# A change to a kernel

A Trainium2 kernel in raw Bass. Each change is traced through the code before it is run; then its result is given, and at the end why.

## The inputs

From the reference program:

~~~python
D_MODEL = 1024
BATCH = 1
SEQ = 1024
DEPTH = 1
DEC_BATCH = 8
DEC_SEQ = 4
PAST_LEN = 4096
PAGE_SIZE = 128
POOL_WINDOWS = (2, 4, 8, 16)
N_POOL_GROUPS = len(POOL_WINDOWS)
POOL_WIDTH = D_MODEL // 2
POOL_GROUP = POOL_WIDTH // N_POOL_GROUPS
POOL_HIST = max(POOL_WINDOWS) - 1
ATTN_GROUPS = ((128, 1), (512, 4), (2048, 16))
N_ATTN_GROUPS = len(ATTN_GROUPS)
HEAD_DIM = 64
HEADS_PER_GROUP = D_MODEL // 256
GROUP_WIDTH = HEADS_PER_GROUP * HEAD_DIM
ROPE_THETA = 10000.0
QB = 128
D_FF = 11 * D_MODEL // 4
CONV_W = 3
RMS_EPS = 1e-6
GATE_OFF = POOL_WIDTH + 3 * N_ATTN_GROUPS * GROUP_WIDTH
IN_WIDTH = GATE_OFF + 2 * D_MODEL
kernel_name = 'hybrid_pool_dilated_attn_convffn_step'
_drawn_inputs = setup_inputs
def setup_inputs(seed: int = 0) -> dict:
    key = jax.random.key(seed)
    ks = iter(jax.random.split(key, 32))
    def nrm(shape, scale):
        return scale * jax.random.normal(next(ks), shape, jnp.float32)
    wb = [min(w, PAST_LEN) for w, _ in ATTN_GROUPS]
    kvs = (DEPTH, DEC_BATCH)
    hd = (HEADS_PER_GROUP, HEAD_DIM)
    return {
        'x_prompt': nrm((BATCH, SEQ, D_MODEL), 1.0),
        'x_sample': nrm((DEC_BATCH, DEC_SEQ, D_MODEL), 1.0),
        'state_pool': nrm((DEPTH, DEC_BATCH, POOL_HIST, POOL_WIDTH), 1.0),
        'cache_k_w128': nrm(kvs + (wb[0],) + hd, 1.0),
        'cache_v_w128': nrm(kvs + (wb[0],) + hd, 1.0),
        'cache_k_w512': nrm(kvs + (wb[1],) + hd, 1.0),
        'cache_v_w512': nrm(kvs + (wb[1],) + hd, 1.0),
        'cache_k_w2048': nrm(kvs + (wb[2],) + hd, 1.0),
        'cache_v_w2048': nrm(kvs + (wb[2],) + hd, 1.0),
        'state_ffn_conv': nrm((DEPTH, DEC_BATCH, CONV_W - 1, 2 * D_FF), 1.0),
        'norm_mix_pre': 1.0 + nrm((DEPTH, D_MODEL), 0.05),
        'norm_mix_post': 1.0 + nrm((DEPTH, D_MODEL), 0.05),
        'norm_ffn_pre': 1.0 + nrm((DEPTH, D_MODEL), 0.05),
        'norm_ffn_post': 1.0 + nrm((DEPTH, D_MODEL), 0.05),
        'w_in': nrm((DEPTH, D_MODEL, IN_WIDTH), D_MODEL ** -0.5),
        'b_gate': nrm((DEPTH, 2 * D_MODEL), 0.1),
        'pool_w': nrm((DEPTH, N_POOL_GROUPS, POOL_GROUP, POOL_GROUP), POOL_GROUP ** -0.5),
        'pool_scale': 1.0 + nrm((DEPTH, POOL_WIDTH), 0.1),
        'w_branch_pool': nrm((DEPTH, POOL_WIDTH, D_MODEL), POOL_WIDTH ** -0.5),
        'w_branch_attn': nrm((DEPTH, GROUP_WIDTH, D_MODEL), GROUP_WIDTH ** -0.5),
        'w_out': nrm((DEPTH, D_MODEL, D_MODEL), D_MODEL ** -0.5),
        'ffn_w_up': nrm((DEPTH, D_MODEL, 2 * D_FF), D_MODEL ** -0.5),
        'ffn_conv_w': nrm((DEPTH, CONV_W, 2 * D_FF), CONV_W ** -0.5),
        'ffn_conv_b': nrm((DEPTH, 2 * D_FF), 0.02),
        'ffn_w_down': nrm((DEPTH, D_FF, D_MODEL), D_FF ** -0.5),
    }
def setup_inputs(seed=0):
    import zlib
    import numpy as np
    out = dict(_drawn_inputs(seed))
    spreads = {}
    factors = {'ffn_conv_b': 3.542}
    for name, (base, spread) in spreads.items():
        noise = np.random.default_rng([zlib.crc32(name.encode()), seed]).standard_normal(out[name].shape)
        drawn = base * np.exp(spread * noise) if base else spread * noise
        out[name] = __import__('jax').numpy.asarray(drawn.astype(out[name].dtype))
    for name, factor in factors.items():
        out[name] = (out[name] * factor).astype(out[name].dtype)
    return out
~~~

## The kernel

This version passes the check below. Parts that the changes do not touch are left out, as marked.

~~~python
from contextlib import ExitStack
import numpy as np
import concourse.bass as bass
from concourse import mybir
F32 = mybir.dt.float32
F32R = mybir.dt.float32r
ALU = mybir.AluOpType
ACT = mybir.ActivationFunctionType
AX_X = mybir.AxisListType.X
P = 128
D = 1024
KC = D // P
TP = 1024
NB, NT = 8, 4
TS = NB * NT
T = TP + TS
PAST = 4096
NH, DH = 4, 64
GW = NH * DH
WINDOWS = ((128, 1), (512, 4), (2048, 16))
NG = len(WINDOWS)
# ... lines 22 to 53 left out
    rows = np.stack([first_token(g, u) + STRIDE[g] * np.arange(P) for g in range(NG) for u in range(NU)]
                    + [np.tile(np.arange(TP, T), P // TS)])
# ... lines 56 to 69 left out
def build(nc, io):
    ctx = ExitStack()
    with ctx:
# ... lines 73 to 75 left out
        def at(offset):
            place = [base + offset]
            def sb(name, shape, dt=F32):
                t = nc.alloc_sbuf_tensor_at(name, shape, dt, offset=place[0])
                place[0] += -(-4 * int(np.prod(shape[1:])) // 64) * 64
                assert place[0] <= nc.sbuf_usable_end, name
                return t
            sb.end = lambda: place[0] - base
            return sb
        sb = at(0)
        ident = sb("ident", [P, P])
# ... lines 87 to 95 left out
        pss = sb("pss", [P, 2, NTILE])
        prms = sb("prms", [P, 2, NTILE])
# ... lines 98 to 106 stand in the diff
        sden = sb("sden", [P, 1])
        srd = sb("srd", [P, 1])
        assert sb.end() == PNAT + 4 * D
        TW = sb.end()
# ... lines 111 to 114 left out
        hT_hi = sb("hT_hi", [P, KC, T], F32R)
        hT_lo = sb("hT_lo", [P, KC, T], F32R)
        V = sb.end()
        sb = at(TW)
# ... lines 119 to 122 left out
        sb = at(V)
        xnat = sb("xnat", [P, NTILE, D])
        X_END = sb.end()
        sb = at(V)
# ... lines 127 to 132 left out
        sb = at(X_END)
# ... lines 134 to 140 left out
        sb = at(W_END)
# ... lines 142 to 145 left out
        assert sb.end() <= ROPE
        Y = X_END
        sb = at(Y)
        poolT_hi = sb("poolT_hi", [P, 4, T], F32R)
        poolT_lo = sb("poolT_lo", [P, 4, T], F32R)
# ... lines 151 to 157 stand in the diff
        snew = sb("snew", [P, NT, 2, DH])
        smp = [at(SAT_END)("smp0", [P, HK, 2 * TS], F32R), sb("smp1", [P, HK, 2 * TS], F32R)]
        assert QKV_END <= Z
        sb, sb_ = at(PNAT), at(SPT)
        vnat = [sb(f"vnat{s}", [P, GW]) for s in range(3)] + [sb_("vnat3", [P, GW])]
        assert sb.end() <= SAT_END and sb_.end() <= SPT_END
        sb = at(Z)
# ... lines 165 to 174 left out
        sb = at(PM)
        gb = sb("gb", [P, D])
        junk = sb("junk", [P, D])
        NK = NG * P + NT + 2
        sb = at(Z)
        S_ = sb("S_", [P, NK])
        P_ = sb("P_", [P, NK])
        sq = sb("sq", [P, NT + 2, DH])
        sb = at(Y)
# ... lines 184 to 189 left out
        sb = at(V)
# ... lines 191 to 202 left out
        sb = at(V)
        sg = sb("sg", [P, T])
        ct = sb("ct", [P, NG, OW])
        vt = [sb(f"vt{g}", [P, 1 if g == 0 else NT, GW]) for g in range(NG)]
        cnum = sb("cnum", [P, NG, GW])
        an = sb("an", [P, NTILE - 1, GW])
        cmx = sb("cmx", [P, NH])
        cd = sb("cd", [P, NG, NH])
# ... lines 211 to 216 stand in the diff
        attnT_lo = sb("attnT_lo", [P, 2, T], F32R)
        wo_stage = [sb(f"wo_stage{k}", [P, D]) for k in range(4)]
        assert sb.end() <= Y
        BA_STAGE = Y + 2 * 4 * T
        wo_stage += [at(o)(f"wo_stage{4 + i}", [P, D]) for i, o in enumerate((BA_STAGE, BA_STAGE + 4 * D, TW, TW + 4 * D))]
        sb = at(HT)
# ... lines 223 to 229 left out
        sb = at(Z + 4 * KC * T)
# ... lines 231 to 237 left out
        sb = at(HT)
# ... lines 239 to 262 left out
        sb = at(XB + 3 * 4 * D)
# ... lines 264 to 267 left out
        sb = at(Z + 4 * KC * T)
# ... lines 269 to 273 left out
        for i, sb in ((2, at(Y)), (3, at(Z))):
# ... lines 275 to 281 left out
        sb, sb_ = at(Y + 4 * HK * T), at(Z + 4 * HK * T)
# ... lines 283 to 289 left out
        PS = ctx.enter_context(nc.psum_tensor("PS", [P, 8, 512], F32))
# ... lines 291 to 293 left out
        ats = nc.dram_tensor("ats", (TS * NH, DH), F32, kind="Internal").ap()
# ... lines 295 to 340 left out
        pool_set = sem("pool_set")
# ... lines 342 to 395 left out
        p_nat = sem("p_nat")
        sig_done = sem("sig_done")
# ... lines 398 to 409 left out
        c_turned = sem("c_turned")
        c_hi = sem("c_hi")
        c_lo = sem("c_lo")
        s_rows_in = sem("s_rows_in")
        sk_in = [sem(f"sk_in{s}") for s in range(2)]
        s_prod = sem("s_prod")
        s_sum = sem("s_sum")
        s_turned = sem("s_turned")
        s_step = sem("s_step")
        s_negm = sem("s_negm")
        s_exp = sem("s_exp")
        s_pT_out = sem("s_pT_out")
        sv_in = [sem(f"sv_in{g}") for g in range(NG)]
        s_pv = sem("s_pv")
        s_oT = sem("s_oT")
        ats_out = sem("ats_out")
# ... lines 426 to 453 left out
        f_free = sem("f_free")
        y_ready = sem("y_ready")
# ... lines 456 to 461 stand in the diff
        t_sums, TS0 = a_pT_hi, 2 * NU
        wq_in = ((tw_in[0], tw_in[1]), (sk_in[0], sk_in[1]))
        WQ0 = (16 * 14, 16 * NB * NG)
        PAIR_GP, PAIR_GA, PAIR_UP = 2, 10, 14
        NPAIR = PAIR_UP + FC
        N_STATE = 2 * NG + 1 + NB
        N_CACHE = 2 * NG * NB + 1
        block = ctx.enter_context(nc.Block())
        @block.sync
        def _(sp):
# ... lines 472 to 475 left out
            def load_xr(n):
# ... lines 477 to 480 left out
                else:
                    sp.dma_start(xr[0][0:OWN, :], xp[LAST:TP]).then_inc(xr_in[0], 16)
# ... lines 483 to 579 left out
            def load_rows(n):
                for g in range(NG):
                    sp.wait_ge(s_pv, n * NG + (g + 1))
                    sp.dma_start(vt[g][:, 0, :] if g == 0 else vt[g][:, :, :], cached(1, g, n)).then_inc(sv_in[g], 16)
                sp.wait_ge(c_done, n + 1)
                sp.dma_start(ct[:, :, :], os_[:, bass.ds(n * P, P), :].rearrange("g p c -> p g c")).then_inc(ct_in, 16)
# ... lines 586 to 590 left out
            sp.wait_ge(p_nat, 1)
# ... lines 592 to 598 left out
                    c0 = GATE + D + (2 * i + a) * P
                    load_tw(2 * (PAIR_GA + i) + a, a, w_in[:, :, c0:c0 + P], KC)
# ... lines 601 to 614 stand in the diff
                if k >= 6:
                    sp.wait_ge(tw_lo_done, 2 * PAIR_UP + k - 6 + 1)
# ... lines 617 to 635 left out
            def load_history(f):
                sp.wait_ge(chist_t, f)
                sp.dma_start(chist[0:2 * NB, :, :], ch[:, bass.ds(f, 1)].rearrange("r o a p -> r (o a) p")).then_inc(chist_in, 16)
# ... lines 639 to 641 left out
            for i, n in enumerate(ORDER):
                t0, rows = tile_of(n)
                sp.wait_ge(o_x2, i + 1 + 2)
                sp.dma_start(x2s[t0:t0 + rows, :], xb[i % 4][0:rows, :]).then_inc(x2_out, 16)
                sp.wait_ge(x2_out, 16 * (i + 1) + U0)
# ... lines 647 to 653 stand in the diff
            with sp.Fori(0, NB) as b:
                for a, name in ((0, "k"), (1, "v")):
                    load_up(b * 2 + (a + 1))
                    load_history(b * 2 + (a + 1))
                    for g, (w, _) in enumerate(WINDOWS):
                        shift(outs[name, g, "s"][bass.ds(b, 1), 0:w - NT, :], caches[g][a][bass.ds(b, 1), NT:w, :])
# ... lines 660 to 690 left out
            for q in range(NWD, len(DOWN)):
                load_down(q)
                if q == 8:
# ... lines 694 to 698 left out
                    sp.dma_start(xnat[0:TS, 8, :], x2s[TP:T, :]).then_inc(x_in[2], 16)
# ... lines 700 to 715 left out
        def _(pool):
# ... lines 717 to 749 left out
            def sample_product(g, b):
# ... lines 751 to 753 left out
                pool.tensor_tensor(qb[n % 2][:, :, :], k, qb[n % 2][:, :, :], ALU.mult).then_inc(s_prod, 1)
# ... lines 755 to 774 left out
            for g, (w, _) in enumerate(WINDOWS):
                for a, name in ((1, "k"), (2, "v")):
                    state(outs[name, g, "s"][:, w - NT:w, :],
                          zs[g, :, a * GW:(a + 1) * GW].rearrange("(b t) c -> b t c", t=NT))
            pool.wait_ge(p_nat, 1)
# ... lines 780 to 787 stand in the diff
                pool.wait_ge(wq_in[1][0], f * 16 + (WQ0[1] + 16))
                pool.wait_ge(wq_in[1][1], f * 16 + (WQ0[1] + 16))
                pool.tensor_tensor(ws_sum[0][:, :, :], x21, x22, ALU.add).then_inc(w_sum, 1)
                pool.wait_ge(wq_in[0][0], f * 16 + (WQ0[0] + 16))
                pool.wait_ge(w_sum, f * 4 + (U0 + 1))
                pool.tensor_tensor(ws_sum[1][:, :, :], ws_sum[0][:, :, :], x11, ALU.subtract).then_inc(w_sum, 1)
                pool.tensor_tensor(ws_sum[2][:, :, :], x11, x21, ALU.subtract).then_inc(w_sum, 1)
# ... lines 795 to 797 left out
                pool.tensor_tensor(ws_sum[3][:, :, :], x12, ws_sum[1][:, :, :], ALU.subtract).then_inc(w_sum, 1)
            def second_half(i):
# ... lines 800 to 803 left out
                pool.tensor_tensor(t_sum[4][:, :, a:b], h1[:, HK:KC, a:b], t_sum[2][:, :, a:b], ALU.subtract).then_inc(t_sums, 1)
            def low_t(count, n, b):
                pool.wait_ge(t_hi_done, U0 + count)
                pool.tensor_tensor(t_lo[n][:, :, b * BH:(b + 1) * BH], t_sum[n][:, :, b * BH:(b + 1) * BH],
                                   t_hi[n][:, :, b * BH:(b + 1) * BH].bitcast(F32), ALU.subtract).then_inc(t_sums, 1)
# ... lines 809 to 814 left out
            pool.memset(chist[:, :, :], 0.0).then_inc(pool_set, 1)
# ... lines 816 to 822 left out
            def store(i, x, more=True):
                f = i * 2 + x
                pool.wait_ge(act_ready, f + 1)
                pool.dma_start(acts[bass.ds(f * P, P), :], cact[x][:, :]).then_inc(act_out[x], 16)
# ... lines 827 to 829 left out
                pool.dma_start(cp[:, bass.ds(f, 1)].rearrange("r o a p -> r (o a) p"), cnat[0:2, :, :]).then_inc(cnat_out, 16)
# ... lines 831 to 839 left out
        def _(pe):
# ... lines 841 to 905 left out
            def score_unit(g, u):
# ... lines 907 to 909 left out
                for h in range(NH):
                    c, hh = divmod(h, 2)
                    half = slice(hh * DH, hh * DH + DH)
# ... lines 913 to 953 left out
            for n in range(NTILE):
# ... lines 955 to 957 left out
                if n == 4:
                    pe.wait_ge(const_in, 16 * 8)
                    pe.transpose(PS[:, 6, 0:NPAR_A], par_a[:, :], ident[0:NPAR_A, 0:NPAR_A])
                    pe.transpose(PS[:, 6, NPAR_A:NPAR_A + NPAR_B], par_b[:, :], ident[0:NPAR_B, 0:NPAR_B]).then_inc(par_turned, 1)
# ... lines 962 to 972 left out
            def channels(pair, s, kc, x_hi, x_lo, free, copied, between=None, first=None):
                bank = 3 * s if first is None else first
                pe.wait_ge(tw_lo_done, pair * 2 + (s + 1 + 2))
                pe.wait_ge(free, copied)
                for k in range(kc):
                    if between and k in between:
                        between[k]()
                    for j, (w, x) in enumerate(((tw_hi, x_hi), (tw_hi, x_lo), (tw_lo, x_hi))):
                        for b in range(NBLK):
                            last = pe.matmul(PS[:, bank + b, 0:BW], w[s][:, k, :], x[:, k, b * BW:(b + 1) * BW],
                                             start=(k == 0 and j == 0), stop=(k == kc - 1 and j == 2))
                last.then_inc(tp_done[s], 1)
# ... lines 985 to 1001 left out
            pe.wait_ge(s_sum, NB * NG)
            for g in range(NG):
                last = pe.transpose(PS[:, 7, g * P:(g + 1) * P], sct[:, g, :], ident[:, :])
            last.then_inc(s_turned, 1)
            pe.wait_ge(phist_in, 32)
            for c in range(4):
                last = pe.transpose(PS[:, 6, c * P:c * P + NB * HIST], phist[:, c * P:(c + 1) * P],
# ... lines 1009 to 1015 stand in the diff
            pe.wait_ge(pw_split, 2)
            channels(1, 0, KC, hT_hi, hT_lo, p_ext, 1, {3: lambda: map_pooled(0)})
            pe.wait_ge(p_out_lo, 1)
            channels(1, 1, KC, hT_hi, hT_lo, p_ext, 2, {3: lambda: map_pooled(1)})
            pe.wait_ge(p_out_lo, 2)
            channels(PAIR_GP, 0, KC, hT_hi, hT_lo, p_ext, 3, {3: lambda: map_pooled(2)})
            map_pooled(3)
            pe.wait_ge(s_pT_out, 1)
            for m in range(4):
# ... lines 1025 to 1067 stand in the diff
                    pe.wait_ge(ba_split, 2)
                    pe.wait_ge(c_lo, 5 + 1)
                    pe.wait_ge(sga_done, 1)
# ... lines 1071 to 1074 left out
                for k in range(2):
                    for n, (w, x) in enumerate(((ba_hi, attnT_hi), (ba_hi, attnT_lo), (ba_lo, attnT_hi))):
                        for b in range(NBLK):
                            last = pe.matmul(PS[:, bank + b, 0:BW], w[:, k, j * P:(j + 1) * P], x[:, k, b * BW:(b + 1) * BW],
                                             start=(k == 0 and n == 0), stop=(k == 1 and n == 2))
                last.then_inc(ba_done, 1)
# ... lines 1081 to 1087 stand in the diff
            for j in range(2, KC):
                channels(PAIR_GA + j // 2, j % 2, KC, hT_hi, hT_lo, sga_done, j, first=3)
# ... lines 1090 to 1225 left out
        def _(act):
# ... lines 1227 to 1318 left out
            def pool_ext(m):
# ... lines 1320 to 1330 left out
                act.activation(ptail[:, m, :], PS[:, 3 * s + 2, BW - TS - HIST:BW], ACT.Copy).then_inc(p_ext, 1)
            def pool_hi(m):
# ... lines 1333 to 1335 left out
                act.activation(zp_hi[:, :], zp[:, :], ACT.Copy).then_inc(p_hi, 1)
            def pool_scaled(m):
                act.wait_ge(p_mm, m + 1)
                if m == 0:
                    act.wait_ge(s_sum, NG * NB)
# ... lines 1341 to 1366 left out
            act.activation(pw_hi[:, :, :], pw_stage[:, :, :], ACT.Copy).then_inc(pw_split, 1)
            act.wait_ge(s_negm, 1)
            act.activation(P_[:, :], S_[:, :], ACT.Exp, bias=snm[:, 0:1], scale=SCALE, accum_out=sden[:, 0:1]).then_inc(s_exp, 1)
            for m in range(4):
# ... lines 1371 to 1375 left out
                if m == 0:
                    act.wait_ge(s_turned, 2)
                    act.activation(sPT[:, :, :].rearrange("p g k -> p (g k)"), PS[:, 7, 0:NG * P], ACT.Copy).then_inc(s_pT_out, 1)
# ... lines 1379 to 1396 stand in the diff
                    act.wait_ge(sum_done, j - 1)
                bank = 3 if j else 0
                act.activation(sga[j % 2][:, :].rearrange("p (b t) -> p b t", b=NBLK), PS[:, bank:bank + 3, 0:BW], ACT.Sigmoid,
                               bias=bgate[:, j + KC:j + KC + 1]).then_inc(sga_done, 1)
            def attn_turned(i):
                act.wait_ge(c_turned, i + 1)
                act.activation(attnT_hi[:, :, 2 * i * P:2 * (i + 1) * P].rearrange("p c (x t) -> p c x t", x=2),
                               PS[:, 7, :].rearrange("p (x c t) -> p c x t", x=2, c=2), ACT.Copy).then_inc(c_hi, 1)
            def split_wo(k):
                if k < 4:
                    act.wait_ge(qw_in[k], 16 * (4 * NG + 1))
                else:
# ... lines 1409 to 1415 stand in the diff
            gate_attn(0)
            split_tw(PAIR_GA + 1, 0, KC)
            attn_turned(2)
            act.wait_ge(ba_in, 16)
# ... lines 1420 to 1426 stand in the diff
                    split_tw(PAIR_GA + j // 2 + 1, j % 2, KC)
                if j == KC - 2:
                    act.wait_ge(tp_done[0], PAIR_UP)
                    act.wait_ge(sum_done, KC - 2)
                    act.activation(mg_first[:, 0:KC - 2, :], merged[:, 0:KC - 2, 0:P], ACT.Copy).then_inc(mg_hi_done, 1)
            for k in range(KC):
                split_wo(k)
            def split_merged(i):
                t0, rows = tile_of(ORDER[i])
                act.wait_ge(o_mm, i + 1)
                act.activation(mg_hi[i % 2][:, :, 0:rows], merged[:, :, t0:t0 + rows], ACT.Copy).then_inc(mg_hi_done, 1)
# ... lines 1438 to 1458 left out
            def out_turned(i):
# ... lines 1460 to 1467 left out
                act.activation(h2_hi[:, HK:KC, t0:t0 + rows], both[:, HK:KC, 0:rows], ACT.Copy).then_inc(ht_hi[1], 1)
            def split_weights(q, slot, src):
                if not isinstance(q, int) or q >= 4:
                    act.wait_ge(p_done, q + (U0 - 3))
                act.activation(wr_hi[slot][:, :, :], src, ACT.Copy).then_inc(w_hi, 1)
# ... lines 1473 to 1478 left out
            def split_t(n, b):
                act.activation(t_hi[n][:, :, b * BH:(b + 1) * BH], t_sum[n][:, :, b * BH:(b + 1) * BH], ACT.Copy).then_inc(t_hi_done, 1)
            act.wait_ge(sum_done, KC)
            act.activation(mg_first[:, KC - 2:KC, :], merged[:, KC - 2:KC, 0:P], ACT.Copy).then_inc(mg_hi_done, 1)
# ... lines 1483 to 1599 left out
        def _(dve):
# ... lines 1601 to 1675 left out
            def maxima(g, u):
# ... lines 1677 to 1683 left out
                add = mask[:, 2 * P:3 * P] if g == 2 else mask[:, lo:2 * P]
# ... lines 1685 to 1763 left out
            dve.tensor_tensor(pw_lo[:, :, :], pw_stage[:, :, :], pw_hi[:, :, :].bitcast(F32), ALU.subtract).then_inc(pw_split, 1)
            dve.memset(pext[:, 0:16], 0.0).then_inc(p_step, 1)
            dve.memset(pext[:, 16 + TP:EW].rearrange("p (b t) -> p b t", t=20)[:, :, 0:1], 0.0).then_inc(p_step, 1)
            steps = [2]
            def step(ins):
                ins.then_inc(p_step, 1)
                steps[0] += 1
                dve.wait_ge(p_step, steps[0])
            def pool_tile(m):
# ... lines 1773 to 1784 left out
                dve.scalar_tensor_tensor(zp[:, TP:T].rearrange("p (b t) -> p b t", t=NT), tail[0], 1.0 / w, tail[1],
                                         ALU.mult, ALU.subtract).then_inc(p_zp, 1)
            def pool_low(m):
                dve.wait_ge(p_hi, m + 1)
                dve.tensor_tensor(zp_lo[:, :], zp[:, :], zp_hi[:, :].bitcast(F32), ALU.subtract).then_inc(p_lo, 1)
            def pool_scaled(m):
                bank = (3, 0, 3, 3)[m]
                dve.wait_ge(p_out_hi, m + 1)
                dve.scalar_tensor_tensor(poolT_lo[:, m, :].rearrange("p (b t) -> p b t", b=NBLK),
                                         PS[:, bank:bank + 3, 0:BW], pscale[:, m:m + 1],
                                         poolT_hi[:, m, :].rearrange("p (b t) -> p b t", b=NBLK).bitcast(F32),
                                         ALU.mult, ALU.subtract).then_inc(p_out_lo, 1)
            done = [2 * NG]
            def sstep(ins):
                ins.then_inc(s_step, 1)
                done[0] += 1
                dve.wait_ge(s_step, done[0])
            dve.wait_ge(s_rows_in, 16 * (NG * NH + 2 * NT * NH))
            sstep(dve.tensor_tensor(sq[:, 0:NT, :], snew[:, :, 0, :], srow[:, 0, 0:1, :].to_broadcast([P, NT, DH]), ALU.mult))
            sstep(dve.tensor_tensor(sq[:, NT:NT + 2, :], srow[:, 1:3, 1, :], srow[:, 1:3, 0, :], ALU.mult))
            sstep(dve.tensor_reduce(S_[:, NG * P:NK], sq[:, :, :], AX_X, ALU.add))
            sstep(dve.tensor_tensor(S_[:, NG * P:NG * P + NT], S_[:, NG * P:NG * P + NT], smask[:, P:P + NT], ALU.add))
            dve.wait_ge(s_turned, 1)
            sstep(dve.tensor_tensor(S_[:, 0:P], PS[:, 7, 0:P], smask[:, 0:P], ALU.add))
            sstep(dve.tensor_copy(S_[:, P:NG * P], PS[:, 7, P:NG * P]))
# ... lines 1810 to 1829 stand in the diff
                dve.tensor_tensor(merged[:, bass.ds(j, 1), :].rearrange("p a (b t) -> p (a b) t", b=NBLK), PS[:, 3:6, 0:BW],
                                  sg[:, :].rearrange("p (b t) -> p b t", b=NBLK), ALU.mult).then_inc(merge_done, 1)
            NSTEP = 10
            def combine(n):
                done = [0]
                def step(ins):
                    ins.then_inc(c_step, 1)
                    done[0] += 1
                    dve.wait_ge(c_step, n * NSTEP + done[0])
                mx, den = ct[:, :, GW:GW + NH], ct[:, :, GW + NH:OW]
                dve.wait_ge(ct_in, n * 16 + 16)
                step(dve.tensor_tensor(cmx[:, :], mx[:, 0, :], mx[:, 1, :], ALU.max))
                step(dve.tensor_tensor(cmx[:, :], cmx[:, :], mx[:, 2, :], ALU.max))
                dve.tensor_tensor(cd[:, :, :], mx, cmx[:, :].unsqueeze(1).to_broadcast([P, NG, NH]), ALU.subtract)\
                   .then_inc(c_diff, 1)
                dve.wait_ge(c_exp, n + 1)
                step(dve.tensor_tensor(cwt[:, :, :], ce[:, :, :], den, ALU.mult))
                step(dve.tensor_tensor(ctot[:, :], cwt[:, 0, :], cwt[:, 1, :], ALU.add))
                step(dve.tensor_tensor(ctot[:, :], ctot[:, :], cwt[:, 2, :], ALU.add))
                step(dve.reciprocal(ctot[:, :], ctot[:, :]))
                step(dve.tensor_tensor(cwt[:, :, :], ce[:, :, :], ctot[:, :].unsqueeze(1).to_broadcast([P, NG, NH]), ALU.mult))
                for g in range(NG):
                    part = dve.tensor_tensor(cnum[:, g, :].rearrange("p (h d) -> p h d", d=DH),
                                             ct[:, g, 0:GW].rearrange("p (h d) -> p h d", d=DH),
                                             cwt[:, g, :].unsqueeze(2).to_broadcast([P, NH, DH]), ALU.mult)
                step(part)
                step(dve.tensor_tensor(cnum[:, 0, :], cnum[:, 0, :], cnum[:, 1, :], ALU.add))
                step(dve.tensor_tensor(cnum[:, 0, :], cnum[:, 0, :], cnum[:, 2, :], ALU.add))
                dve.tensor_copy(an[:, bass.ds(n, 1), :].rearrange("p a c -> p (a c)"), cnum[:, 0, :]).then_inc(c_done, 1)
# ... lines 1859 to 1873 stand in the diff
                dve.tensor_tensor(lo, PS[:, 7, :].rearrange("p (x c t) -> p c x t", x=2, c=2), hi.bitcast(F32),
                                  ALU.subtract).then_inc(c_lo, 1)
            def gated_attn(j):
# ... lines 1877 to 1879 left out
                dve.tensor_tensor(g[:, :].rearrange("p (b t) -> p b t", b=NBLK), PS[:, bank:bank + 3, 0:BW],
                                  g[:, :].rearrange("p (b t) -> p b t", b=NBLK), ALU.mult).then_inc(ba_used, 1)
                dve.wait_ge(ba_used, j + 1)
                dve.tensor_tensor(merged[:, j, :], merged[:, j, :], g[:, :], ALU.add).then_inc(sum_done, 1)
            def low_wo(k):
# ... lines 1885 to 1893 stand in the diff
            low_attn(2)
            dve.wait_ge(ba_split, 1)
# ... lines 1896 to 1903 stand in the diff
                low_tw(PAIR_GA + j // 2 + 1, j % 2, KC)
            gated_attn(KC - 4)
            gated_attn(KC - 3)
            def low_first(lo, hi, part):
                dve.wait_ge(mg_hi_done, part)
                dve.tensor_tensor(mg_lo[:, lo:hi, 0:P], merged[:, lo:hi, 0:P], mg_first[:, lo:hi, :].bitcast(F32),
                                  ALU.subtract).then_inc(mg_done, 1)
# ... lines 1911 to 1922 left out
            def low_merged(i):
                t0, rows = tile_of(ORDER[i])
                dve.wait_ge(mg_hi_done, i + 2)
                dve.tensor_tensor(mg_lo[:, :, t0:t0 + rows], merged[:, :, t0:t0 + rows], mg_hi[i % 2][:, :, 0:rows].bitcast(F32),
                                  ALU.subtract).then_inc(mg_done, 1)
            def residual(i):
# ... lines 1929 to 1933 left out
                dve.scalar_tensor_tensor(row[0:rows, :], PS[0:rows, 2 * (i % 2):2 * (i % 2) + 2, :].rearrange("p b n -> p (b n)"),
                                         prstd[0:rows, 0, n:n + 1], gpost[0:rows, :], ALU.mult, ALU.mult).then_inc(o_step, 1)
                dve.wait_ge(o_step, i * 2 + 2)
                dve.wait_ge(x_in[i % 4], 16 * (i // 4 + 1))
                dve.tensor_tensor(xb[i % 4][0:rows, :], xb[i % 4][0:rows, :], row[0:rows, :], ALU.add).then_inc(o_x2, 1)
            def renorm(i):
# ... lines 1940 to 1944 left out
                dve.scalar_tensor_tensor(row[0:rows, :], xb[i % 4][0:rows, :], rstd[0:rows, 1, n:n + 1], gb2[0:rows, :],
                                         ALU.mult, ALU.mult).then_inc(hn_ready[1], 1)
            steps = [0]
            def out_turned(i):
# ... lines 1949 to 1955 left out
                if front == rows:
                    dve.tensor_tensor(h2_lo[:, :, t0:t0 + rows], both[:, :, 0:rows], h2_hi[:, :, t0:t0 + rows].bitcast(F32),
                                      ALU.subtract).then_inc(ht_done[1], 1)
                    return
                dve.tensor_tensor(t_sum[1][:, :, a:b], y12, h1[:, 0:HK, a:b], ALU.subtract).then_inc(t_step, 1)
# ... lines 1961 to 1965 left out
                dve.tensor_tensor(t_sum[2][:, :, a:b], y22, t_sum[1][:, :, a:b], ALU.subtract).then_inc(t_step, 1)
# ... lines 1967 to 1969 left out
            def low_weights(q, slot, src):
                dve.wait_ge(w_hi, q + (U0 + 1))
                dve.tensor_tensor(wr_lo[slot][:, :, :], src, wr_hi[slot][:, :, :].bitcast(F32), ALU.subtract).then_inc(w_lo, 1)
# ... lines 1973 to 1976 left out
            def low_t(count, n, b):
                dve.wait_ge(t_hi_done, U0 + count)
                dve.tensor_tensor(t_lo[n][:, :, b * BH:(b + 1) * BH], t_sum[n][:, :, b * BH:(b + 1) * BH],
                                  t_hi[n][:, :, b * BH:(b + 1) * BH].bitcast(F32), ALU.subtract).then_inc(t_lo_done, 1)
# ... lines 1981 to 1998 left out
            dve.wait_ge(t_sums, TS0 + 6)
            low_t(5, 2, 1)
# ... lines 2001 to 2007 stand in the diff
                return x.rearrange("p (b t) -> p b t", t=width)
            def low_down(q):
# ... lines 2010 to 2012 left out
                dve.tensor_tensor(wd_lo[slot][:, :], wd_stage[slot][:, :], wd_hi[slot][:, :].bitcast(F32), ALU.subtract)
# ... lines 2014 to 2021 left out
            def c11(f):
                dve.wait_ge(p_done, f * 7 + (U0 + 2))
                dve.wait_ge(u_out, f + (U0 + 1))
                dve.tensor_tensor(cext[0][:, 2:2 + HALF].rearrange("p (b t) -> p b t", b=2), PS[:, 0:2, 0:BH], p1[:, :, :],
                                  ALU.add).then_inc(c_out, 1)
            def with_p6(f):
                dve.wait_ge(p_done, f * 7 + (U0 + 3))
                dve.tensor_tensor(u2[:, :, :], PS[:, 4:6, 0:BH], p1[:, :, :], ALU.add).then_inc(c_out, 1)
            def with_p7(f):
                dve.wait_ge(p_done, f * 7 + (U0 + 4))
                dve.wait_ge(c_out, f * 7 + (U0 + 2))
                dve.tensor_tensor(u3[:, :, :], PS[:, 2:4, 0:BH], u2[:, :, :], ALU.add).then_inc(c_out, 1)
            def c21(f):
                dve.wait_ge(p_done, f * 7 + (U0 + 5))
                dve.wait_ge(c_out, f * 7 + (U0 + 3))
                dve.tensor_tensor(cext[1][:, 2:2 + HALF].rearrange("p (b t) -> p b t", b=2), PS[:, 0:2, 0:BH], u3[:, :, :],
                                  ALU.add).then_inc(c_out, 1)
# ... lines 2039 to 2043 left out
            def c22(f):
                dve.wait_ge(p_done, f * 7 + (U0 + 6))
                dve.tensor_tensor(u2[:, :, :], PS[:, 4:6, 0:BH], u2[:, :, :], ALU.add).then_inc(c_out, 1)
# ... lines 2047 to 2058 left out
            def near(f, a):
                dve.wait_ge(conv0[a], f + 1)
                dve.scalar_tensor_tensor(cacc[a][:, 2:CW_], cext[a][:, 1:CW_ - 1], taps[1][:, bass.ds(f + a * FC, 1)],
                                         cacc[a][:, 2:CW_], ALU.mult, ALU.add).then_inc(conv_step, 1)
            def far(f, a):
                dve.wait_ge(conv_step, f * 2 + (2 - a))
                dve.scalar_tensor_tensor(cacc[a][:, 2:CW_], cext[a][:, 0:CW_ - 2], taps[0][:, bass.ds(f + a * FC, 1)],
                                         cacc[a][:, 2:CW_], ALU.mult, ALU.add).then_inc(conv_done[a], 1)
# ... lines 2067 to 2166 left out
~~~

## The check

Each version is built for the chip and then run in the instruction-level simulator with its race detector on. The run must end, and the outputs must be finite and agree with the reference within bounds. A version can fail by a data race, a semaphore race, a deadlock, NaN or inf, wrong values, a read of memory that it has not written, or a refusal by the build. The simulator fills memory that was never written with NaN and refuses most reads of bytes that still belong to an earlier tile.

## Change 1, to the kernel above

~~~diff
--- before.py
+++ after.py
@@ -98,9 +98,8 @@
         prstd = sb("prstd", [P, 2, NTILE])
         PNAT = sb.end()
         pnat = sb("pnat", [HIST + TS, PW])
-        sat = sb("sat", [TS, GW])
-        SAT_END = sb.end()
-        oT = sb("oT", [DH, P])
+        SAT_END = sb.end() + 4 * GW
+        sPT = sb("sPT", [P, NG, P])
         oacc = sb("oacc", [P, DH])
         smx = sb("smx", [P, 1])
         snm = sb("snm", [P, 1])
@@ -151,7 +150,8 @@
         Z = sb.end()
         merged = sb("merged", [P, KC, T])
         SPT = sb.end()
-        sPT = sb("sPT", [P, NG, P])
+        sh, sl = at(SPT)("sh", [P, NT * GW], F32R), at(SPT + 4 * NT * GW)("sl", [P, NT * GW], F32R)
+        sb("vnat_room", [P, NG, P])
         SPT_END = sb.end()
         sct = sb("sct", [P, NG, P])
         srow = sb("srow", [P, NG, 3, DH])
@@ -211,6 +211,8 @@
         ce = sb("ce", [P, NG, NH])
         cwt = sb("cwt", [P, NG, NH])
         ctot = sb("ctot", [P, NH])
+        sacc = [sb(f"sacc{s}", [P, NT, GW]) for s in range(2)]
+        pick = sb("pick", [P, 2 * NB + TS], F32R)
         assert sb.end() <= Y
         sb = at(V)
         attnT_hi = sb("attnT_hi", [P, 2, T], F32R)
@@ -456,6 +458,8 @@
         y_out = [sem(f"y_out{s}") for s in range(3)]
         state_out = sem("state_out")
         cache_out = sem("cache_out")
+        s_norm, s_mul, s_hi, s_lo, s_sample, new_in = s_exp, s_prod, s_negm, s_sum, s_turned, s_rows_in
+        NORM0, MUL0, HI0, LO0, SAMPLE0, NEW0 = 1, NG * NB, 1, NG * NB, 2, 16 * (NG * NH + 2 * NT * NH)
         w_sum, w_hi, w_lo, p_done, u_out, c_out = a_max, a_qkT, a_negm, a_turned, a_exp, a_out
         t_step, t_hi_done, t_lo_done, x2_out = a_scored, a_pT_lo, a_pv, a_pT
         HALF_TILES = [i for i, n in enumerate(ORDER) if n * P + P > HALF]
@@ -601,14 +605,16 @@
             load_ga(0)
             sp.wait_ge(tp_done[1], PAIR_GA)
             sp.dma_start(ba_stage[:, :, :], w_ba).then_inc(ba_in, 16)
+            sp.wait_ge(ats_out, 16)
+            sp.wait_ge(s_lo, LO0 + NB - 1)
+            sp.dma_start(sacc[0][0:NB, :, :].rearrange("b t c -> b (t c)"), ats.rearrange("(b r) d -> b (r d)", b=NB)).then_inc(new_in, 16)
             load_ga(1)
-            sp.wait_ge(ats_out, 16)
-            sp.dma_start(sat[:, :], ats.rearrange("(r h) d -> r (h d)", h=NH)).then_inc(s_rows_in, 16)
+            sp.wait_ge(s_oT, 2)
             sp.dma_start(gpost[:, :], io["norm_mix_post"][0].partition_broadcast(P)).then_inc(gain_in, 16)
             sp.dma_start(gb2[:, :], io["norm_ffn_pre"][0].partition_broadcast(P)).then_inc(gain_in, 16)
             load_ga(2)
             load_ga(3)
-            sp.wait_ge(c_turned, 4)
+            sp.wait_ge(c_turned, 4 + 1)
             for k in range(KC):
                 if k == 4:
                     sp.wait_ge(ba_split, 2)
@@ -647,7 +653,7 @@
                 if i + 4 < NTILE:
                     sp.wait_ge(hn_ready[1], i + 1)
                     load_x(i + 4)
-            sp.wait_ge(pool_set, 2)
+            sp.wait_ge(pool_set, 3)
             load_history(0)
             def shift(dst, src):
                 sp.dma_start(dst, src).then_inc(cache_out, 16)
@@ -780,8 +786,31 @@
             state(io["pool_p"][0, 0], pnat[0:HIST, :])
             for b in range(NB):
                 state(io["pool_s"][0, b, HIST - NT:HIST, :], pnat[HIST + NT * b:HIST + NT * (b + 1), :])
-            pool.wait_ge(s_oT, 2)
+            def cached_values(b):
+                acc = sacc[b % 2]
+                def weights(g):
+                    return sPT[:, g, b * NT * NH:(b + 1) * NT * NH]
+                pool.wait_ge(sv_in[0], 16 * (b + 1))
+                if b >= 2:
+                    pool.wait_ge(s_lo, LO0 + b - 1)
+                pool.tensor_tensor(acc[:, :, :].rearrange("p t (h d) -> p t h d", d=DH),
+                                   vt[0][:, 0:1, :].rearrange("p t (h d) -> p t h d", d=DH).to_broadcast([P, NT, NH, DH]),
+                                   weights(0).rearrange("p (t h) -> p t h", h=NH).unsqueeze(3).to_broadcast([P, NT, NH, DH]),
+                                   ALU.mult).then_inc(s_pv, 1)
+                for g in range(1, NG):
+                    pool.wait_ge(sv_in[g], 16 * (b + 1))
+                    v = vt[g][:, :, :].rearrange("p t (h d) -> p (t h) d", d=DH)
+                    pool.tensor_tensor(v, v, weights(g).unsqueeze(2).to_broadcast([P, NT * NH, DH]), ALU.mult).then_inc(s_mul, 1)
+                    pool.wait_ge(s_mul, MUL0 + 2 * b + g)
+                    pool.wait_ge(s_pv, NG * (b + 1) + g)
+                    pool.tensor_tensor(acc[:, :, :], acc[:, :, :], vt[g][:, :, :], ALU.add).then_inc(s_pv, 1)
+            pool.memset(pick[:, :], 0.0)
+            pool.memset(pick[:, NB:NB + 1], 1.0).then_inc(pool_set, 1)
+            pool.wait_ge(s_oT, 1)
             pool.dma_start(ats, oacc[:, :]).then_inc(ats_out, 16)
+            pool.wait_ge(s_pT_out, 1)
+            for b in range(NB):
+                cached_values(b)
             def sums(f):
                 x11, x12, x21, x22 = (tw_stage[a][:, h * HK:(h + 1) * HK, :] for a in range(2) for h in range(2))
                 pool.wait_ge(w_lo, f * 7 + (U0 - 1))
@@ -1009,7 +1038,7 @@
                                     ident[0:NB * HIST, 0:NB * HIST])
             last.then_inc(pool_hist_t, 1)
             channels(0, 1, KC, hT_hi, hT_lo, p_out_lo, 0)
-            pe.wait_ge(s_exp, 1)
+            pe.wait_ge(s_norm, NORM0 + 1)
             for g in range(NG):
                 last = pe.transpose(PS[:, 7, g * P:(g + 1) * P], P_[:, g * P:(g + 1) * P], ident[:, :])
             last.then_inc(s_turned, 1)
@@ -1025,43 +1054,38 @@
                 last = pe.transpose(PS[0:HIST + TS, 7, m * P:(m + 1) * P], ptail[:, m, :], ident[:, :])
             last.then_inc(pool_hist_t, 1)
             pe.wait_ge(p_out_lo, 4)
-            def weigh_cached(j):
-                for g in range(NG):
-                    pe.wait_ge(sv_in[g], j * 16 + 16)
-                    for h in range(NH):
-                        if g == 0:
-                            rows = sPT[:, 0, :].rearrange("p (b t h) -> p b t h", t=NT, h=NH)[:, bass.ds(j, 1), :, h]
-                            out = PS[0:DH, 6, 0:P].rearrange("p (b t h) -> p b t h", t=NT, h=NH)[:, bass.ds(j, 1), :, h]
-                            last = pe.matmul(out.rearrange("p b t -> p (b t)"), vt[0][:, 0, h * DH:(h + 1) * DH],
-                                             rows.rearrange("p b t -> p (b t)"), start=True, stop=True)
-                            continue
-                        for t in range(NT):
-                            r = j * (NT * NH) + (t * NH + h)
-                            last = pe.matmul(PS[0:DH, 6, bass.ds(r + g * P, 1)], vt[g][:, t, h * DH:(h + 1) * DH],
-                                             sPT[:, g, bass.ds(r, 1)], start=True, stop=True)
-                    last.then_inc(s_pv, 1)
+            def weigh_cached(b):
+                if b == 0:
+                    pe.wait_ge(pool_set, 2)
+                    pe.wait_ge(p_nat, 1)
+                pe.wait_ge(s_lo, LO0 + b + 1)
+                for i, x in enumerate((sh, sl)):
+                    for half in range(2):
+                        last = pe.matmul(PS[0:TS, 6 + half, :], pick[:, NB - b:NB - b + TS], x[:, half * 512:(half + 1) * 512],
+                                         start=(b == 0 and i == 0), stop=(b == NB - 1 and i == 1))
+                last.then_inc(s_sample, 1)
             channels(PAIR_GP, 1, 4, poolT_hi, poolT_lo, merge_done, 1)
-            weigh_cached(0)
-            with pe.Fori(1, KC) as j:
-                channels(j + PAIR_GP, 0, KC, hT_hi, hT_lo, sig_done, j + 1)
+            for j in range(1, KC):
+                early = {1: lambda: weigh_cached(j - 2)} if j >= 2 else None
+                channels(j + PAIR_GP, 0, KC, hT_hi, hT_lo, sig_done, j + 1, early)
                 channels(j + PAIR_GP, 1, 4, poolT_hi, poolT_lo, merge_done, j + 1)
-                weigh_cached(j)
+            weigh_cached(NB - 2)
             def turn_attn(i):
                 pe.wait_ge(c_done, 2 * i + 2 + 1)
+                pe.wait_ge(s_oT, 2)
                 pe.wait_ge(c_lo, i + 1)
                 for x in range(2):
                     for c in range(2):
                         last = pe.transpose(PS[:, 7, (2 * x + c) * P:(2 * x + c + 1) * P],
                                             an[:, 2 * i + x, c * P:(c + 1) * P], ident[:, :])
                 last.then_inc(c_turned, 1)
-            def turn_heads():
-                pe.wait_ge(s_oT, 1)
-                pe.transpose(PS[:, 6, NG * P:NG * P + DH], oT[:, :], ident[0:DH, 0:DH]).then_inc(s_turned, 1)
             def turn_sample():
-                pe.wait_ge(s_rows_in, 16 * (NG * NH + 2 * NT * NH + 1))
+                pe.wait_ge(s_oT, 2)
                 pe.wait_ge(c_lo, 4 + 1)
                 for c in range(2):
-                    last = pe.transpose(PS[:, 7, c * TS:(c + 1) * TS], sat[:, c * P:(c + 1) * P], ident[0:TS, 0:TS])
+                    for t in range(NT):
+                        last = pe.transpose(PS[:, 7, (c * NT + t) * NB:(c * NT + t + 1) * NB], sacc[0][0:NB, t, c * P:(c + 1) * P],
+                                            ident[0:NB, 0:NB])
                 last.then_inc(c_turned, 1)
             def branch(j, bank):
                 if j == 0:
@@ -1081,7 +1105,7 @@
             pe.wait_ge(merge_done, KC + 1)
             pe.wait_ge(p_nat, 1)
             channels(PAIR_GA, 0, KC, hT_hi, hT_lo, sig_done, KC + 1,
-                     {1: turn_heads, 3: lambda: turn_attn(0), 6: lambda: turn_attn(1)})
+                     {3: lambda: weigh_cached(NB - 1), 5: lambda: turn_attn(0), 7: lambda: turn_attn(1)})
             channels(PAIR_GA, 1, KC, hT_hi, hT_lo, merge_done, KC + 1,
                      {1: lambda: turn_attn(2), 4: lambda: turn_attn(3), 7: turn_sample})
             branch(0, 0)
@@ -1379,18 +1403,25 @@
             pool_scaled(3)
             act.wait_ge(pool_hist_t, 2)
             act.activation(pnat[:, :], PS[0:HIST + TS, 7, :], ACT.Copy).then_inc(p_nat, 1)
+            def high_sample(b):
+                act.wait_ge(s_pv, NG * (b + 1) + 3)
+                if b:
+                    act.wait_ge(s_sample, SAMPLE0 + b)
+                act.activation(sh[:, :], sacc[b % 2][:, :, :].rearrange("p t c -> p (t c)"), ACT.Copy).then_inc(s_hi, 1)
             def gate(j, last):
                 nxt = (PAIR_GA, KC) if last else (j + (PAIR_GP + 1), 4)
                 split_tw(nxt[0], 0, KC)
                 act.wait_ge(tp_done[0], j + (PAIR_GP + 1))
                 act.wait_ge(merge_done, j + 1)
                 act.activation(sg[:, :], PS[:, 0:3, 0:BW], ACT.Sigmoid, bias=bgate[:, bass.ds(j, 1)]).then_inc(sig_done, 1)
+                if j:
+                    high_sample(j - 1)
                 split_tw(nxt[0], 1, nxt[1])
                 act.wait_ge(c_diff, j + 1)
                 act.activation(ce[:, :, :], cd[:, :, :], ACT.Exp, scale=SCALE).then_inc(c_exp, 1)
-            with act.Fori(0, KC - 1) as j:
-                gate(j, False)
-            gate(KC - 1, True)
+            for j in range(KC):
+                gate(j, j == KC - 1)
+            high_sample(NB - 1)
             def gate_attn(j):
                 act.wait_ge(tp_done[j % 2], j // 2 + PAIR_GA + 1)
                 if j >= 2:
@@ -1409,7 +1440,6 @@
                     act.wait_ge(xr_in[k - 4], (80, 48, 48, 48)[k - 4])
                 act.activation(wo_hi[:, k, :], wo_stage[k][:, :], ACT.Copy).then_inc(wo_hi_done, 1)
             act.wait_ge(merge_done, KC + 1)
-            act.wait_ge(s_pv, NG * NB + 3)
             act.wait_ge(c_done, 8 + 1)
             attn_turned(0)
             attn_turned(1)
@@ -1420,7 +1450,8 @@
             act.activation(ba_hi[:, :, :], ba_stage[:, :, :], ACT.Copy).then_inc(ba_split, 1)
             attn_turned(3)
             act.wait_ge(c_turned, 4 + 1)
-            act.activation(attnT_hi[:, :, TP:T], PS[:, 7, 0:2 * TS].rearrange("p (c t) -> p c t", c=2), ACT.Copy).then_inc(c_hi, 1)
+            act.activation(attnT_hi[:, :, TP:T].rearrange("p c (b t) -> p c b t", t=NT),
+                           PS[:, 7, 0:2 * TS].rearrange("p (c t b) -> p c b t", c=2, b=NB), ACT.Copy).then_inc(c_hi, 1)
             for j in range(1, KC):
                 gate_attn(j)
                 if j < KC - 2:
@@ -1810,20 +1841,32 @@
             sstep(dve.tensor_reduce(smx[:, :], S_[:, :], AX_X, ALU.max))
             dve.tensor_scalar(snm[:, :], smx[:, :], -SCALE, None, ALU.mult).then_inc(s_negm, 1)
             dve.wait_ge(s_exp, 1)
+            def done_new(ins):
+                ins.then_inc(s_oT, 1)
             sstep(dve.reciprocal(srd[:, :], sden[:, :]))
+            dve.tensor_scalar(P_[:, :], P_[:, :], srd[:, 0:1], None, ALU.mult).then_inc(s_norm, 1)
+            dve.wait_ge(s_norm, NORM0 + 1)
             sstep(dve.tensor_scalar(oacc[:, :], snew[:, 0, 1, :], P_[:, NG * P:NG * P + 1], None, ALU.mult))
             for n in range(1, NT + 2):
                 v = snew[:, n, 1, :] if n < NT else srow[:, n - NT + 1, 2, :]
-                sstep(dve.scalar_tensor_tensor(oacc[:, :], v, P_[:, NG * P + n:NG * P + n + 1], oacc[:, :], ALU.mult, ALU.add))
+                (done_new if n == NT + 1 else sstep)(dve.scalar_tensor_tensor(oacc[:, :], v, P_[:, NG * P + n:NG * P + n + 1], oacc[:, :], ALU.mult, ALU.add))
             for m in range(4):
                 pool_tile(m)
                 if m:
                     pool_scaled(m - 1)
                 pool_low(m)
             pool_scaled(3)
+            def low_sample(b):
+                dve.wait_ge(s_hi, HI0 + b + 1)
+                if b:
+                    dve.wait_ge(s_sample, SAMPLE0 + b)
+                dve.tensor_tensor(sl[:, :], sacc[b % 2][:, :, :].rearrange("p t c -> p (t c)"), sh[:, :].bitcast(F32),
+                                  ALU.subtract).then_inc(s_lo, 1)
             def gated(j, last):
                 nxt = (PAIR_GA, KC) if last else (j + (PAIR_GP + 1), 4)
                 low_tw(nxt[0], 0, KC)
+                if j:
+                    low_sample(j - 1)
                 low_tw(nxt[0], 1, nxt[1])
                 dve.wait_ge(sig_done, j + 1 + 1)
                 dve.wait_ge(tp_done[1], j + (PAIR_GP + 1))
@@ -1859,15 +1902,15 @@
                 assert done[0] == NSTEP
             for s in range(4):
                 dve.wait_ge(ost_out[s], 16 * NG * NU // 4)
-            with dve.Fori(0, KC - 1) as j:
-                gated(j, False)
+            for j in range(KC):
+                gated(j, j == KC - 1)
+                if j == KC - 1:
+                    low_sample(NB - 1)
                 combine(j)
-            gated(KC - 1, True)
-            combine(KC - 1)
-            dve.wait_ge(s_pv, NB * NG + 3)
-            sstep(dve.tensor_copy(oT[:, :], PS[0:DH, 6, 0:P]))
-            sstep(dve.tensor_tensor(oT[:, :], PS[0:DH, 6, P:2 * P], oT[:, :], ALU.add))
-            dve.tensor_tensor(oT[:, :], PS[0:DH, 6, 2 * P:3 * P], oT[:, :], ALU.add).then_inc(s_oT, 1)
+            dve.wait_ge(s_sample, SAMPLE0 + NB)
+            dve.wait_ge(new_in, NEW0 + 16)
+            new = sacc[0][0:NB, :, :].rearrange("b t c -> b (t c)")
+            dve.tensor_tensor(new, PS[0:NB, 6:8, :].rearrange("b x c -> b (x c)"), new, ALU.add).then_inc(s_oT, 1)
             def low_attn(i):
                 dve.wait_ge(c_hi, i + 1)
                 lo, hi = (x[:, :, 2 * i * P:2 * (i + 1) * P].rearrange("p c (x t) -> p c x t", x=2) for x in (attnT_lo, attnT_hi))
@@ -1885,9 +1928,6 @@
                 dve.wait_ge(wo_hi_done, k + 1)
                 dve.tensor_tensor(wo_lo[:, k, :], wo_stage[k][:, :], wo_hi[:, k, :].bitcast(F32), ALU.subtract)\
                    .then_inc(wo_lo_done, 1)
-            dve.wait_ge(s_turned, 3)
-            sstep(dve.tensor_tensor(oacc[:, :], PS[:, 6, NG * P:NG * P + DH], oacc[:, :], ALU.add))
-            dve.tensor_scalar(oacc[:, :], oacc[:, :], srd[:, 0:1], None, ALU.mult).then_inc(s_oT, 1)
             low_attn(0)
             low_attn(1)
             low_tw(PAIR_GA + 1, 0, KC)
@@ -1896,8 +1936,9 @@
             dve.tensor_tensor(ba_lo[:, :, :], ba_stage[:, :, :], ba_hi[:, :, :].bitcast(F32), ALU.subtract).then_inc(ba_split, 1)
             low_attn(3)
             dve.wait_ge(c_hi, 4 + 1)
-            dve.tensor_tensor(attnT_lo[:, :, TP:T], PS[:, 7, 0:2 * TS].rearrange("p (c t) -> p c t", c=2),
-                              attnT_hi[:, :, TP:T].bitcast(F32), ALU.subtract).then_inc(c_lo, 1)
+            dve.tensor_tensor(attnT_lo[:, :, TP:T].rearrange("p c (b t) -> p c b t", t=NT),
+                              PS[:, 7, 0:2 * TS].rearrange("p (c t b) -> p c b t", c=2, b=NB),
+                              attnT_hi[:, :, TP:T].rearrange("p c (b t) -> p c b t", t=NT).bitcast(F32), ALU.subtract).then_inc(c_lo, 1)
             for j in range(1, KC - 2):
                 if j > 1:
                     gated_attn(j - 2)
@@ -2001,7 +2042,7 @@
             low_t(6, 3, 1)
             low_t(4, 1, 0)
             low_t(8, 1, 1)
-            dve.wait_ge(pool_set, 2)
+            dve.wait_ge(pool_set, 3)
             for a in range(2):
                 dve.memset(cext[a][:, 0:2], 0.0)
             def samples(x, width):
~~~

### Trace

1. The diff, hunk by hunk.
 - Layout: `sat` and `oT` go, `sPT` moves behind `pnat`; `sh`/`sl` are placed at SPT; `vnat_room` keeps the old size; `sacc[0..1]` and `pick` follow `ctot`.
 - Semaphores: `s_norm, s_mul, s_hi, s_lo, s_sample, new_in` alias older ones with bases 1, 24, 1, 24, 2, NEW0.
 - sp: `ats` is loaded into `sacc[0][0:NB]`; gains wait for `s_oT` 2; `wo_stage` waits for `c_turned` 5; `pool_set` goes 2 to 3.
 - pool: `cached_values(b)`, the `pick` memsets, and an earlier `ats` store.
 - pe: `weigh_cached` sums partitions through `pick` into banks 6 and 7; `turn_heads` goes; `turn_sample` reads `sacc[0]`.
 - act: `high_sample`, an unrolled gate loop, a new attention tail view.
 - dve: normalised `P_`, `low_sample`, an unrolled loop, a final add.

2. Layout at PNAT. `pnat` takes 2048 bytes and `sPT` 3·128·4 = 1536, to 3584. `oacc` takes 256, to 3840, and the four [P,1] tiles take 64 each, to 4096. The assert `sb.end() == PNAT + 4 * D` holds. `vnat[2]` at 2048..3072 overlaps the new `sPT`, where formerly `vnat3` overlapped the old one. The last readers of `vnat` are left out.

3. Layout at V, with OW = 264 from `mx`/`den`. `sg` 4224, `ct` 3168, `vt` 1024+4096+4096, `cnum` 3072, `an` 8192 make 27872. Five small tiles of 64 make 28192, `sacc` 8192 makes 36384, `pick` 192 makes 36576. Y is V + 9·4096 = 36864, so the assert holds with 288 bytes left.

4. Do `sh`/`sl` overwrite live `sct`, `srow` or `snew`? The first write is `high_sample(0)`, which waits for `s_pv` 6. Those increments come from pool after `pool.wait_ge(s_oT, 1)`, and the first `s_oT` is `done_new`, the last reader of `srow` and `snew`. `sct` was read before `s_turned` 1, for which dve waited. That path is ordered.

5. `cached_values`. `load_rows` wants `n * NG + (g + 1)`, consistent with three initial counts of `s_pv`. For b = 0: g = 0 brings it to 4; the g = 1 add waits for 3+1 = 4 and makes 5; g = 2 waits for 5 and makes 6. For b = 7: 24+1 = 25 and 26 are the waits, and 27 the end, matching act's `NG * (b + 1) + 3`. `s_mul` waits are 25 and 26 for b = 0, matching the two products. Reusing `sacc[b % 2]` at b = 2 waits for `s_lo` 25, the end of `low_sample(0)`.

6. Values. `weights(g)` covers columns b·16..b·16+15 in (t h) order, the old `r`. `pick[:, NB - b:NB - b + TS]` has its 1.0 at column b, so output row b receives the sum. `start` occurs once per bank, at b = 0. `ats` rows are (b t h), so `b (r d)` lines up with (t c).

7. `pick` is written by two pool memsets with no wait between; the second overlaps one column. Could the zero land last? Each Q7 core serves the same partitions in both and finishes its share of one instruction before starting the next, by the Trainium skill's GPSIMD page. Whether the detector wants a semaphore here is not shown. pe waits for `pool_set` 2, consistent with chist moving to 3.

8. `sh` reuse: `high_sample(b)` waits for `s_sample` 2 + b, which is `weigh_cached(b - 1)` complete; that had waited for `s_lo` of b - 1. Reads of the old `sh` are over.

9. Middle trip, j = 3. act `gate(3)`: splits pair 6 slot 0, waits for `tp_done[0]` 6, sigmoid, `high_sample(2)`, splits slot 1, waits for `c_diff` 4. dve `gated(3)`: `low_tw(6, 0)`, `low_sample(2)` (`s_hi` 4), `low_tw(6, 1)`, the merge, then `combine(3)`, which raises `c_diff`. pe ran `weigh_cached(1)` inside `channels(5, 0)`, giving `s_sample` 4 as `high_sample(2)` and `low_sample(2)` need. The two orders agree.

10. Last trip, j = 7. The dve code is `gated(j, j == KC - 1)`, then `if j == KC - 1: low_sample(NB - 1)`, then `combine(j)`. `low_sample(7)` opens with `dve.wait_ge(s_hi, HI0 + b + 1)`, that is 1 + 7 + 1 = 9. `s_hi` holds one count from `s_negm` and one per `high_sample`, so 9 needs `high_sample(7)`.

11. Where does act issue `high_sample(7)`? After the whole loop: `for j in range(KC): gate(j, j == KC - 1)` and then `high_sample(NB - 1)`. The inner calls, `high_sample(j - 1)`, reach only 6. `gate(7)` ends with `act.wait_ge(c_diff, j + 1)`, value 8, before its Exp.

12. Could `c_diff` reach 8 without `combine(7)`? `combine` increments it once per call, so `combine(0..6)` gives 7. A spare initial count would let the old `gate(j)` read `cd` before `combine(j)` had written it, so the base is 0 in a passing kernel, in line with `c_exp, n + 1`. The eighth count comes from `combine(7)`, which stands behind `low_sample(7)` on dve.

13. The cycle is closed: dve waits for `s_hi` 9 from act; act waits for `c_diff` 8 from dve. Both waits stand in their own engine's stream ahead of the increment the other needs. In the former code `combine(KC - 1)` followed `gated` directly, so this wait had no counterpart.

14. The others follow. pe blocks in `channels(PAIR_GA, 0)` at k = 3 on `s_lo` 32, and `new_in` does not help because dve never reaches it. sp can load `sacc[0]` after `s_lo` 31, but then stops at `s_oT` 2.

15. Weighing. The left-out earlier tenants of V are only possible trouble; the act/dve cycle is met on every schedule. The kernel should stop in the eighth trip, with dve in `low_sample(7)` and act in `gate(7)`; a deadlock is forecast.

Verdict before the run: it deadlocks (chance of passing: 3 in 100).

### Result

The version was refused by the build.

~~~text
AssertionError: memset: ap has dtype dt.float32r, which MEMSET cannot write (the compiler back end fails NEFF generation with NCC_IXCG864, an ISA check); memset a float32 bitcast of the access pattern instead, ap.bitcast(dt.float32), which fills it with the constant's float32 bits (a float32r matmul truncates the low 12 mantissa bits of whatever the tile holds)
  line 2205, in kernel: build(nc, io)
  line 721, in build: @block.gpsimd
  line 807, in _: pool.memset(pick[:, :], 0.0)
~~~

## Trying a fix

The build stops at `pool.memset(pick[:, :], 0.0)`: MEMSET cannot write dt.float32r. The change allocates `pick` as `F32R`, because `weigh_cached` uses it as the stationary operand beside the `F32R` tiles `sh` and `sl`. The next line, which stores 1.0, has the same slip. A repair can fill the bytes through a float32 view and keep the tile's dtype for the matmul; 0.0 and 1.0 lose nothing to the truncation of low mantissa bits. Splitting the zero fill around column `NB` also removes the unguarded overlap of step 7. The refusal hides the cycle of steps 10 to 13: `low_sample(7)` wants `s_hi` 9, while `gate(7)` wants `c_diff` 8 from `combine(7)`. Issuing `low_sample(NB - 1)` after the last `combine` matches the order on act.

~~~diff
--- before.py
+++ after.py
@@ -805,6 +805,7 @@
                     pool.wait_ge(s_pv, NG * (b + 1) + g)
                     pool.tensor_tensor(acc[:, :, :], acc[:, :, :], vt[g][:, :, :], ALU.add).then_inc(s_pv, 1)
-            pool.memset(pick[:, :], 0.0)
-            pool.memset(pick[:, NB:NB + 1], 1.0).then_inc(pool_set, 1)
+            pool.memset(pick[:, 0:NB].bitcast(F32), 0.0)
+            pool.memset(pick[:, NB + 1:2 * NB + TS].bitcast(F32), 0.0)
+            pool.memset(pick[:, NB:NB + 1].bitcast(F32), 1.0).then_inc(pool_set, 1)
             pool.wait_ge(s_oT, 1)
             pool.dma_start(ats, oacc[:, :]).then_inc(ats_out, 16)
@@ -1905,7 +1906,6 @@
             for j in range(KC):
                 gated(j, j == KC - 1)
-                if j == KC - 1:
-                    low_sample(NB - 1)
                 combine(j)
+            low_sample(NB - 1)
             dve.wait_ge(s_sample, SAMPLE0 + NB)
             dve.wait_ge(new_in, NEW0 + 16)
~~~

The float32 views meet the build's rule, and the three disjoint fills cover all 48 columns before `pool_set` reaches 2. With `combine(7)` first, `c_diff` reaches 8, act issues `high_sample(7)`, and `s_hi` reaches 9; pe then gets `s_lo` 32. No count or size changes. The remaining risk is a race with left-out tenants of V under `sacc` or `pick`, or with `vnat` under the moved `sPT`, and further refusals by the build. The odds are about even. Chance of passing: 50 in 100.

The patched version passed the check.

The run confirms that the float32 views and the new order pass together, though not on a chip. It tested neither hunk alone, so the cycle was never shown by a run, and the split of the zero fill is not shown to be needed. The patch cures the refusal and the cycle and keeps the whole change. The cycle could instead be opened on act, with `high_sample(NB - 1)` ahead of `gate(7)`'s wait for `c_diff`; that was not tried.

## Why change 1 failed

The message gives the deciding rule, an ISA check of the compiler back end: a memset has to write through a dtype that MEMSET supports, whatever dtype the matmul needs. Before the change no tile `pick` existed, and the memsets that are printed are not shown on an F32R tile.

The second fault has its own rule: two engines must not each wait for an increment that stands behind the other's wait. Before the change `combine(KC - 1)` followed the last `gated` directly, so no wait for a later increment of act stood on dve ahead of the increment of `c_diff` that act awaited.

On a chip. The build refuses this version, so no program exists and nothing reaches a chip.

The trace in hindsight. Step 7 missed the fault. Its sentence "`pick` is written by two pool memsets with no wait between" is true, but the step tested order only and took the operand as legal. The declaration `F32R` stands in the printed diff, and no other printed memset is shown with a tile declared F32R. Setting the declaration beside the new memset raised the question; the rule itself is the builder's.

Steps 10 to 13 hold: they found a second fault that the printed code supports. No run showed it, because the refusal came first. The patched version does not have it, since `combine(7)` now precedes `low_sample(7)`. Step 15 ranked it first without asking whether the program would be built, so its forecast of a deadlock in the eighth trip was wrong.

Step 4 omitted a tenant: `sl` ends at SPT + 8192, but `snew` ends at SPT + 7424, so its last 768 bytes lie on `smp1`. Step 2 likewise omitted `smp0`, which starts at PNAT + 3072, so its first 512 bytes lie under the end of the moved `sPT`. The uses of `smp0` and `smp1` are left out, so their order cannot be judged from the printed lines. The patched version keeps that layout and passes. Step 3 counted `ct` at 3168 bytes, but `sb` rounds each tile up to a multiple of 64, so `ct` takes 3200, `pick` ends at V + 36608 and 256 bytes are left, not 288; the assert still holds.

To carry over. When a change adds a memset, check the dtype of the access pattern through which it writes before tracing waits: MEMSET cannot write float32r, but can write a float32 bitcast of it.
